# A change to a kernel

A Trainium2 kernel in Tile. Each change is traced through the code before it is run; then its result is given, and at the end why.

## The inputs

From the reference program:

~~~python
D_MODEL = 1024
BATCH = 1
SEQ = 256
DEPTH = 1
CHUNK = 64
LEFT_CHUNKS = 8
BAND = LEFT_CHUNKS + 1
N_HEADS = 16
HEAD_DIM = 64
D_ATTN = N_HEADS * HEAD_DIM
MAX_REL = 128
D_RNN = D_MODEL
N_RG_BLOCKS = 16
RG_BLOCK = D_RNN // N_RG_BLOCKS
CONV_W = 4
RG_C = 8.0
D_FF = ((8 * D_MODEL // 3 + 255) // 256) * 256
IN_COLS = 3 * D_ATTN + 2 * D_RNN + 2 * D_MODEL
EPS = 1e-6
NEG_INF = -1e30
DEPTH_2 = 2
N_A = DEPTH_2 // 2
N_B = DEPTH_2 - N_A
D_FF_2 = ((8 * D_MODEL // 3 + 127) // 128) * 128
FFN_RES_SCALE = 0.5
D_A = 2 * D_MODEL
CHUNK_2 = 128
SGU_GROUPS = 8
SGU_GROUP_DIM = D_A // SGU_GROUPS
SB_HEADS = 16
SB_HEAD_DIM = D_MODEL // SB_HEADS
SB_KV_HEADS = 4
SB_GROUP = SB_HEADS // SB_KV_HEADS
Q_BLOCK = 128
NORM_EPS = 1e-6
LN_EPS = 1e-5
_drawn_inputs = setup_inputs
def setup_inputs(seed=0):
    out = dict(first_inputs(seed))
    for name, value in second_inputs(seed + 1).items():
        if name != "x":
            out[name + "_2"] = value
    return out
def setup_inputs(seed=0):
    import zlib
    import numpy as np
    out = dict(_drawn_inputs(seed))
    spreads = {}
    factors = {'b_merge': 25.842,
     'conv_b': 3.2,
     'b_rg_r': 45.292,
     'b_rg_i': 30.01,
     'ffn_norm_2': 3.855,
     'mix_norm_2': 3.931,
     'a_ln_g_2': 32.289,
     'a_ln_b_2': 32.185,
     'a_b_s_2': 4.838,
     'kv_norm_2': 19.639,
     'final_norm_2': 8.295}
    for name, (base, spread) in spreads.items():
        noise = np.random.default_rng([zlib.crc32(name.encode()), seed]).standard_normal(out[name].shape)
        drawn = base * np.exp(spread * noise) if base else spread * noise
        out[name] = __import__('jax').numpy.asarray(drawn.astype(out[name].dtype))
    for name, factor in factors.items():
        out[name] = (out[name] * factor).astype(out[name].dtype)
    return out
~~~

## The kernel

This version passes the check below. Parts that the changes do not touch are left out, as marked.

~~~python
import numpy as np
import concourse.bacc as bacc
import concourse.bass as bass
import concourse.tile as tile
from concourse import mybir
from concourse.bass_utils import run_bass_kernel_spmd
from concourse.masks import make_identity
F32 = mybir.dt.float32
F32R = mybir.dt.float32r
BF16 = mybir.dt.bfloat16
AF = mybir.ActivationFunctionType
ALU = mybir.AluOpType
AX = mybir.AxisListType.X
PSUM = bass.MemoryType.PSUM
S = 256
D = 1024
FF = 2816
NJ = FF // 128
NEG = -1e30
NB = 8
LA = NB - 1
NRAW = 3
def ffn_plan(n):
    w, o = f"{n}_in", f"{n}_out"
    g = [[("K", w, kp, (0, NJ, 1, NJ + 1)) for kp in pair] for pair in ((0, 1), (2, 3))]
    for kind, i in ffn_order():
        if kind == "G":
            g.append([("A", w, i), ("A", w, NJ + i)])
        else:
            g.append([("R", o, 2 * i), ("R", o, 2 * i + 1)])
    return g
def ffn_order():
    seq, j, r = [("G", 2), ("G", 3), ("G", 4), ("R", 0)], 5, 1
    while j < NJ:
        for _ in range(2):
            if j < NJ:
                seq.append(("G", j))
                j += 1
        seq.append(("R", r))
        r += 1
    return seq + [("R", i) for i in range(r, NJ // 2)]
def kplan(w, cts):
    return [[("K", w, kp, cts) for kp in pair] for pair in ((0, 1), (2, 3))]
def aplan(w, cts):
    return [[("A", w, cts[i]), ("A", w, cts[i + 1])] for i in range(0, len(cts), 2)]
def rplan(w, n):
    return [[("R", w, i), ("R", w, i + 1)] for i in range(0, n, 2)]
O2_ORDER = ((0, 0), (0, 1), (0, 2), (1, 0), (0, 3), (1, 1), (1, 2), (1, 3))
def make_plan():
    g = kplan("w_in", (24, 25, 26, 27)) + aplan("w_in", range(28, 32))
    g += aplan("w_in", range(32, 40))
    g += aplan("w_in", range(48, 56))
    g += aplan("w_in", range(40, 48))
    g += kplan("w_in", (16, 17, 18, 19)) + kplan("w_in", (20, 21, 22, 23))
    g += aplan("w_in", (0, 8)) + rplan("rnn_out", 8)
    for j in range(1, 8):
        g += aplan("w_in", (j, 8 + j))
    g += rplan("attn_out", 8)
    g += kplan("w_o", (0, 1, 2, 3)) + kplan("w_o", (4, 5, 6, 7))
    g += ffn_plan("f0")
    g += ffn_plan("f1")
    for c in range(4):
        g += kplan("a_in", tuple(16 + 4 * c + i for i in range(4)))
    g += aplan("a_in", range(16)) + rplan("a_out", 16)
    g += ffn_plan("f2")
    g += ffn_plan("f3")
    g += kplan("kv", (0, 1, 2, 3))
    g += aplan("q2", range(8))
    o = [("K", "o2", kp, tuple(range(4 * half, 4 * half + 4))) for half, kp in O2_ORDER]
    g += [[o[i], o[i + 1]] for i in range(0, 8, 2)]
    g += ffn_plan("f4")
    return g
PLAN = make_plan()
PARAMS = [
    ("norm_mix_g", 8), ("conv_w", 32), ("conv_b", 8), ("b_r", 8), ("b_i", 8), ("lam", 8),
    ("b_merge", 16), ("norm_ffn_g", 8), ("final_norm_g", 8), ("ffn_norm", 32), ("mix_norm", 16),
    ("ln_g", 16), ("ln_b", 16), ("kv_norm", 8), ("final_norm", 8),
]
OFF = {}
NPAR = 0
for _n, _c in PARAMS:
    OFF[_n] = NPAR
    NPAR += _c
class Builder:
    def __init__(self, tc, dram, pools):
        self.tc, self.nc, self.dram = tc, tc.nc, dram
        self.cp, self.rawp, self.hlp, self.accp, self.wkp = pools
        self.ci = 0
        self.preps = 0
        self.loads = 0
        self.raw = {}
        self.hl = {}
        self.gens = []
        self.R = None
        self.rcol = None
    @property
    def gi(self):
        return self.ci // 2
    def take(self):
        h, l = self.hl.pop(self.ci)
        spec = PLAN[self.ci // 2][self.ci % 2]
        self.ci += 1
        return h, l, spec
    def sb(self, name, shape, dt=F32):
        return self.cp.tile(shape, dt, tag=name, name=name)
    def wk(self):
        return self.wkp.tile([128, 2, 256], F32, tag="wk", name="wk")
    def acc(self):
        return self.accp.tile([128, 2, 256], F32, tag="acc", name="acc")
    def load(self):
        g = self.loads
        if g >= len(PLAN):
            return
        self.loads += 1
        self.raw[g] = self.rawp.tile([128, 2048], F32, tag="raw", name="raw")
        self.nc.sync.dma_start(self.raw[g], self.dram["w"][g])
        if g == 4:
            self.nc.sync.dma_start(self.gw, self.dram["gates"])
    def prep(self, pieces=1):
        n = self.preps
        g, c = divmod(n, 2)
        if g >= len(PLAN):
            return
        self.preps += 1
        nc = self.nc
        raw = self.raw[g][:, c * 1024:(c + 1) * 1024]
        h = self.hlp.tile([128, 1024], F32R, tag="h", name="h")
        l = self.hlp.tile([128, 1024], F32R, tag="l", name="l")
        w = 1024 // pieces
        for i in range(pieces):
            s = slice(i * w, (i + 1) * w)
            nc.scalar.activation(h[:, s], raw[:, s], AF.Copy)
            nc.vector.tensor_tensor(l[:, s], raw[:, s], h[:, s].bitcast(F32), op=ALU.subtract)
        self.hl[n] = (h, l)
        if c == 1:
            del self.raw[g]
            if self.loads < g + 1 + NRAW:
                self.load()
    def spawn(self, gen):
        self.gens.append(gen)
    def start(self, gen):
        next(gen)
        self.gens.append(gen)
    def refill(self, most=2):
        ahead = LA if self.ci > 12 else 4
        for _ in range(most):
            if self.preps < self.ci + ahead:
                self.prep()
    def rounds(self, n=2):
        for _ in range(n):
            keep = []
            for g in self.gens:
                try:
                    next(g)
                    keep.append(g)
                except StopIteration:
                    pass
            self.gens = keep
    def drain(self):
        while self.gens:
            self.rounds(1)
    def group(self, kinds, emit, mid=None, end=None, fills=(2, 2)):
        g = self.gi
        assert tuple(c[0:2] for c in PLAN[g]) == kinds, (g, PLAN[g], kinds)
        for c, hook in ((0, mid), (1, end)):
            emit(c, *self.take())
            if hook:
                hook()
            self.rounds()
            self.refill(fills[c])
    def mm(self, out, lhsT, rhs, start, stop):
        self.nc.tensor.matmul(out, lhsT, rhs, start=start, stop=stop, skip_group_check=True)
    def mm3(self, out, wh, wl, xh, xl, start, stop):
        self.mm(out, wh, xh, start, False)
        self.mm(out, wh, xl, False, False)
        self.mm(out, wl, xh, False, stop)
    def pe_k(self, h, l, kp, xs, outs):
        XH, XL = xs
        order = [(kk, o) for kk in range(2) for o in range(4)]
        if kp == 3:
            order = [(kk, o) for o in range(4) for kk in range(2)]
        for kk, o in order:
            k = 2 * kp + kk
            s = slice(kk * 512 + o * 128, kk * 512 + o * 128 + 128)
            self.mm3(outs[o], h[:, s], l[:, s], XH[:, k, :], XL[:, k, :],
                     start=(k == 0 and o % 2 == 0), stop=(k == 7))
    def pe_a(self, h, l, xs, out, first):
        XH, XL = xs
        for k in range(8):
            s = slice(k * 128, k * 128 + 128)
            self.mm3(out, h[:, s], l[:, s], XH[:, k, :], XL[:, k, :], start=(first and k == 0), stop=(k == 7))
    def pe_r(self, h, l, zh, zl, accs, first, last):
        for o in range(8):
            s = slice(o * 128, o * 128 + 128)
            self.mm3(accs[o // 2][:, o % 2, :], h[:, s], l[:, s], zh, zl,
                     start=(first and o % 2 == 0), stop=last)
    def pe_nat(self, h, l, kp, xs, banks):
        XH, XL = xs
        for kk in range(2):
            k = 2 * kp + kk
            s = slice(kk * 512, kk * 512 + 512)
            for t in range(2):
                ts = slice(t * 128, t * 128 + 128)
                out = banks[t].rearrange("p a b -> p (a b)")
                self.mm(out, XH[:, k, ts], h[:, s], k == 0, False)
                self.mm(out, XH[:, k, ts], l[:, s], False, False)
                self.mm(out, XL[:, k, ts], h[:, s], False, k == 7)
    def par(self, name, i, n=1):
        return self.P[:, OFF[name] + i:OFF[name] + i + n]
    def split_h(self, p, src, g, xs):
        for f in range(2):
            k = 2 * p + f
            self.nc.scalar.activation(xs[0][:, k, :], src[p][:, f, :], AF.Copy, scale=self.par(*g(k)))
    def split_l(self, p, src, g, xs):
        for f in range(2):
            k = 2 * p + f
            self.nc.vector.scalar_tensor_tensor(
                xs[1][:, k, :], src[p][:, f, :], self.par(*g(k)), xs[0][:, k, :].bitcast(F32),
                op0=ALU.mult, op1=ALU.subtract)
    def squares(self, src, dst):
        nc = self.nc
        for p in range(4):
            nc.scalar.activation(dst[p], src[p], AF.Square)
        for p in range(1, 4):
            nc.vector.tensor_tensor(dst[0], dst[0], dst[p], op=ALU.add)
        nc.vector.tensor_tensor(dst[0][:, 0, :], dst[0][:, 0, :], dst[0][:, 1, :], op=ALU.add)
    def stat_mm(self, acc, st, col, first):
        for t in range(2):
            self.mm(st[:, 0, col + t:col + t + 1], acc[:, 0, t * 128:(t + 1) * 128], self.ones[:, 0:1], first and t == 0, True)
    def rpow(self, dst, src):
        self.nc.gpsimd.tensor_tensor(dst, src, self.mhalf[:, 0:src.shape[1]], op=ALU.pow)
    def bcast_mm(self, bank, half, col, start):
        for t in range(2):
            self.mm(bank[:, half, t * 128:(t + 1) * 128], col[:, t:t + 1].to_broadcast([128, 128]), self.ident,
                    start and t == 0, True)
    def stats_a(self, pool=None, kv=False):
        nc = self.nc
        self.st = (pool or self.acc)()
        self.R, self.rcol = (self.Rkv, self.rckv) if kv else (self.Rt, self.rc)
        self.stat_mm(self.sq[0], self.st, 0, True)
        nc.vector.tensor_scalar(self.v2, self.st[:, 0, 0:2], 1.0 / D, 1e-6, op0=ALU.mult, op1=ALU.add)
        self.rpow(self.rcol, self.v2)
    def stats_b(self):
        self.bcast_mm(self.st, 1, self.rcol, False)
        self.nc.scalar.activation(self.R, self.st[:, 1, :], AF.Copy)
    def Rpair(self):
        return self.R.unsqueeze(1).to_broadcast([128, 2, 256])
    def mulR(self, dst, bank):
        self.nc.vector.tensor_tensor(dst, bank, self.Rpair(), op=ALU.mult)
    def hl_split(self, src, zh, zl):
        self.nc.scalar.activation(zh, src, AF.Copy)
        self.nc.vector.tensor_tensor(zl, src, zh.bitcast(F32), op=ALU.subtract)
    def resid(self, p, bank, scale):
        if scale == 1.0:
            self.nc.vector.tensor_tensor(self.X[p], bank, self.X[p], op=ALU.add)
        else:
            self.nc.vector.scalar_tensor_tensor(self.X[p], bank, scale, self.X[p], op0=ALU.mult, op1=ALU.add)
    def setup(self):
        nc, dram = self.nc, self.dram
        self.P = self.sb("par", [128, 224])[:, 0:NPAR]
        self.X = [self.sb(f"x{p}", [128, 2, 256]) for p in range(4)]
        self.XS = (self.sb("xh", [128, 8, 256], F32R), self.sb("xl", [128, 8, 256], F32R))
        self.RR = [self.sb(f"rr{i}", [128, 8, 256], F32R) for i in range(4)]
        self.SA = self.sb("sa", [128, 2080])[:, 0:8 * 259]
        self.SL = {c: self.sb("s" + c, [128, 2048]) for c in "bcdfgh"}
        self.ident = self.sb("ident", [128, 128])
        self.ones = self.sb("ones", [128, 128])
        self.mhalf = self.sb("mhalf", [128, 2])
        self.Rt = self.sb("rt", [128, 256])
        self.R1 = self.sb("r1t", [128, 256])
        self.Rkv = self.sb("rkv", [128, 256])
        self.rckv = self.sb("rckv", [128, 16])[:, 0:2]
        self.v2 = self.sb("v2", [128, 2])
        self.rc = self.sb("rc", [128, 2])
        self.tiny = self.sb("tiny", [128, 1])
        self.c8 = self.sb("c8", [128, 8])
        self.nc8 = self.sb("nc8", [128, 8])
        self.half = self.sb("half", [128, 24])
        self.sq = self.view("b", 4)
        nc.scalar.dma_start(self.P, dram["par"])
        x_load = lambda p: nc.sync.dma_start(self.X[p], dram["x"][:, 2 * p:2 * p + 2, :])
        for f in range(2):
            nc.sync.dma_start(self.X[0][:, f, :], dram["x"][:, f, :])
        self.warm_up()
        for g in range(2):
            t = self.rawp.tile([128, 2048], F32, tag="raw", name="raw")
            for c in range(2):
                if 2 * g + c:
                    x_load(2 * g + c)
                n = 512 if 2 * g + c == 0 else 1024
                for o in range(c * 1024, (c + 1) * 1024, n):
                    nc.sync.dma_start(t[:, o:o + n], dram["w"][g, :, o:o + n])
            self.raw[g] = t
# ... lines 294 to 300 left out
    def warm_up(self):
        nc = self.nc
        nc.vector.memset(self.SL["c"][:, 0:64], 0.0)
        junk = self.SL["c"][:, 0:64].bitcast(BF16)
        bank = self.wk()
        for _ in range(40):
            self.mm(bank[:, 0, 0:128], junk, junk, True, True)
        nc.scalar.preload_act_table_set("exp_and_others")
    def view(self, c, n):
        t = self.SL[c]
        w = 2048 // n
        return [t[:, i * w:(i + 1) * w].rearrange("p (a b) -> p a b", b=256) for i in range(n)]
    def start_k(self, kinds, outs, fills=((2, 2), (2, 2))):
        for gi in range(2):
            self.group(kinds, lambda c, h, l, s: self.pe_k(h, l, s[2], self.XS, outs), fills=fills[gi])
    def block1(self):
        nc, dram = self.nc, self.dram
        SA, SL, RR = self.SA, self.SL, self.RR
# ... lines 319 to 333 left out
        w = ("A", "w_in")
        b = [self.wk(), self.wk()]
        self.start_k((("K", "w_in"),) * 2, [b[0][:, 0, :], b[0][:, 1, :], b[1][:, 0, :], b[1][:, 1, :]])
        def xr_ev(bank, p):
            self.mulR(xr[:, 2 * p:2 * p + 2, 3:259], bank)
            yield
        def a_group(dst_ev, first=None, hold=False):
            bank = self.wk()
            self.group((w, w), lambda c, h, l, s: self.pe_a(h, l, self.XS, bank[:, c, :], c == 0), mid=first,
                       end=None if hold else lambda: self.spawn(dst_ev(bank)))
            return bank
        b.append(a_group(None, self.stats_a, hold=True))
        def first():
            self.stats_b()
            for p in range(3):
                self.spawn(xr_ev(b[p], p))
        a_group(lambda bk: xr_ev(bk, 3), first)
        self.spawn(self.lru(xr, xc, rt, it, gr, gb, ga, gw))
        def mul_ev(dst, p):
            def f(bank):
                self.mulR(dst[:, 2 * p:2 * p + 2, :], bank)
                yield
            return f
# ... lines 357 to 362 left out
        V = SL["c"].rearrange("p (t c) -> p t c", c=1024)
        for cg in range(2):
            banks = [self.wk(), self.wk()]
            def v_ev(banks=banks, cg=cg):
                for t in range(2):
                    nc.scalar.activation(V[:, t, cg * 512:(cg + 1) * 512], banks[t].rearrange("p a b -> p (a b)"),
                                         AF.Copy, scale=self.rcol[:, t:t + 1])
                    yield
# ... lines 371 to 375 left out
        PT = self.carve("b", 1024, 2, 384) + self.carve("d", 1536, 1, 384) + self.carve("f", 1536, 1, 384)
# ... lines 377 to 379 left out
        OH, OL = RR[2], RR[3]
        def att(j, bank, s_alloc, t_alloc):
# ... lines 382 to 391 left out
            for h in range(2):
                ps = s_alloc().rearrange("p a b -> p (a b)")
                sps.append(ps)
                r = slice(64 * h, 64 * h + 64)
                self.mm(ps[:, 0:128], q[r, 0, 0:128], q[r, 1, 0:128], True, True)
                self.mm(ps[:, 128:384], q[r, 0, 128:256], q[r, 1, :], False, True)
            ss = [sS[(2 * j + h) % 4] for h in range(2)]
            sm = [small[:, (2 * j + h) % 4, :] for h in range(2)]
            def bias_add(h):
                nc.vector.scalar_tensor_tensor(ss[h], sps[h][:, 0:384], 0.125, bt[:, h, :], op0=ALU.mult, op1=ALU.add)
            def maxes(h):
                nc.vector.tensor_reduce(sm[h][:, 0:1], ss[h][:, 0:128], AX, ALU.max, negate=True)
                nc.vector.tensor_reduce(sm[h][:, 1:2], ss[h][:, 128:384], AX, ALU.max, negate=True)
            def exps(h):
                nc.scalar.activation(ss[h][:, 0:128], ss[h][:, 0:128], AF.Exp, bias=sm[h][:, 0:1],
                                     accum_out=sm[h][:, 2:3])
                nc.scalar.activation(ss[h][:, 128:384], ss[h][:, 128:384], AF.Exp, bias=sm[h][:, 1:2],
                                     accum_out=sm[h][:, 3:4])
            def norm(h):
                nc.vector.reciprocal(sm[h][:, 4:6], sm[h][:, 2:4])
                nc.vector.tensor_scalar(ss[h][:, 0:128], ss[h][:, 0:128], sm[h][:, 4:5], None, op0=ALU.mult)
                nc.scalar.activation(ss[h][:, 128:384], ss[h][:, 128:384], AF.Copy, scale=sm[h][:, 5:6])
# ... lines 414 to 437 left out
            yield
            ob = self.wk()
            for kt in range(2):
                for h in range(2):
                    r = slice(64 * h, 64 * h + 64)
                    hc = slice((2 * j + h) * 64, (2 * j + h) * 64 + 64)
                    self.mm(ob[r, 0, kt * 128:256], V[:, kt, hc], pts[h][:, kt * 256:kt * 128 + 256], kt == 0, kt == 1)
            self.hl_split(ob[:, 0, :], OH[:, j, :], OL[:, j, :])
            yield
        def qk_group(j):
            pool = self.wk if j in (0, 6, 7) else self.acc
            bank = self.wk()
            self.group((w, w), lambda c, h, l, s: self.pe_a(h, l, self.XS, bank[:, c, :], c == 0),
                       end=lambda: self.start(att(j, bank, pool, pool)),
                       fills=(0, 2))
# ... lines 453 to 458 left out
        def yb_ev():
            for p in range(4):
                sl = slice(2 * p, 2 * p + 2)
                nc.vector.scalar_tensor_tensor(gb[:, sl, :], gb[:, sl, :], 1.0, accs[p], op0=ALU.add, op1=ALU.mult)
                if p % 2:
                    yield
# ... lines 465 to 468 left out
        MH, ML = RR[0], RR[1]
        for r in range(3):
            self.group((("R", "attn_out"),) * 2,
                       lambda c, h, l, s: self.pe_r(h, l, OH[:, s[2], :], OL[:, s[2], :], accs2, s[2] == 0, False))
        def merge(p):
            sl = slice(2 * p, 2 * p + 2)
            nc.vector.scalar_tensor_tensor(ga[:, sl, :], ga[:, sl, :], 1.0, accs2[p], op0=ALU.add, op1=ALU.mult)
            nc.vector.tensor_tensor(ga[:, sl, :], ga[:, sl, :], gb[:, sl, :], op=ALU.add)
            nc.scalar.activation(MH[:, sl, :], ga[:, sl, :], AF.Copy)
        def merge_l(p):
            sl = slice(2 * p, 2 * p + 2)
            nc.vector.tensor_tensor(ML[:, sl, :], ga[:, sl, :], MH[:, sl, :].bitcast(F32), op=ALU.subtract)
# ... lines 481 to 483 left out
        for half in range(2):
            b = [self.wk(), self.wk()]
            outs = [b[0][:, 0, :], b[0][:, 1, :], b[1][:, 0, :], b[1][:, 1, :]]
            def fin(b=b, half=half):
                for i in range(2):
                    p = 2 * half + i
                    self.resid(p, b[i], 0.5)
                    self.split_h(p, self.X, gf, self.XS)
                for i in range(2):
                    self.split_l(2 * half + i, self.X, gf, self.XS)
            for gi in range(2):
                self.group((("K", "w_o"),) * 2,
                           lambda c, h, l, s: self.pe_k(h, l, s[2], (MH, ML), outs),
                           end=fin if gi else None)
        self.squares(self.X, self.sq)
    def carve(self, c, off, n, w):
        return [self.SL[c][:, off + i * w:off + (i + 1) * w] for i in range(n)]
    def lru(self, xr, xc, rt, it, gr, gb, ga, gw):
        nc, P = self.nc, self.par
        SA, SL, RR = self.SA, self.SL, self.RR
        A2 = SA[:, 0:2048]
        def conv(k):
            nc.scalar.activation(xc[:, k, :], xr[:, k, 0:256], AF.Identity, bias=P("conv_b", k), scale=P("conv_w", k))
            for j in range(1, 4):
                nc.vector.scalar_tensor_tensor(xc[:, k, :], xr[:, k, j:j + 256], P("conv_w", 8 * j + k), xc[:, k, :],
                                               op0=ALU.mult, op1=ALU.add)
        def c_const():
            lam = P("lam", 0, 8)
            t = self.sb("lamt", [128, 4, 8])
            ng, u, q, s = (t[:, i, :] for i in range(4))
            nc.vector.tensor_scalar(ng, lam, -1.0, None, op0=ALU.mult)
            nc.vector.tensor_tensor(u, ng, lam, op=ALU.max)
            nc.scalar.activation(u, u, AF.Exp, scale=-1.0)
            nc.vector.tensor_scalar(q, u, 2.0, None, op0=ALU.add)
            nc.vector.reciprocal(q, q)
            nc.vector.tensor_tensor(s, u, q, op=ALU.mult)
            nc.vector.tensor_tensor(q, s, s, op=ALU.mult)
            nc.vector.tensor_scalar(u, q, 1.0 / 15, 1.0 / 13, op0=ALU.mult, op1=ALU.add)
            for d in (11, 9, 7, 5, 3, 1):
                nc.vector.tensor_tensor(u, u, q, op=ALU.mult)
                nc.vector.tensor_scalar(u, u, 1.0 / d, None, op0=ALU.add)
            nc.vector.tensor_tensor(u, u, s, op=ALU.mult)
            nc.vector.tensor_scalar(ng, ng, 0.0, None, op0=ALU.max)
            nc.vector.scalar_tensor_tensor(u, u, 2.0, ng, op0=ALU.mult, op1=ALU.add)
            nc.vector.tensor_scalar(self.c8, u, 8.0, None, op0=ALU.mult)
            nc.vector.tensor_scalar(self.nc8, u, -8.0, None, op0=ALU.mult)
        c_const()
        nc.vector.tensor_scalar(self.half[:, 0:8], P("b_i", 0, 8), 0.5, None, op0=ALU.mult)
        nc.vector.tensor_scalar(self.half[:, 8:24], P("b_merge", 0, 16), 0.5, None, op0=ALU.mult)
        yield
        for k in range(4):
            conv(k)
            yield
            yield
        for p in range(4):
            banks = [self.acc(), self.acc()]
            for wi in range(2):
                for f in range(2):
                    self.mm(banks[wi][:, f, :], gw[:, wi * 8 + 2 * p + f, :], xc[:, 2 * p + f, :], f == 0, True)
            if p < 2:
                conv(2 * p + 4)
            yield
            for f in range(2):
                k = 2 * p + f
                nc.scalar.activation(rt[:, k, :], banks[0][:, f, :], AF.Sigmoid, bias=P("b_r", k))
            yield
            if p < 2:
                conv(2 * p + 5)
            yield
            for f in range(2):
                k = 2 * p + f
                nc.scalar.activation(it[:, k, :], banks[1][:, f, :], AF.Tanh, bias=self.half[:, k:k + 1], scale=0.5)
            yield
            sl = slice(2 * p, 2 * p + 2)
            nc.vector.scalar_tensor_tensor(it[:, sl, :], it[:, sl, :], 1.0, xc[:, sl, :], op0=ALU.add, op1=ALU.mult)
        yield
        tt, aa = xc, rt
        for k in range(8):
            nc.scalar.activation(tt[:, k, :], rt[:, k, :], AF.Tanh, scale=self.c8[:, k:k + 1])
            if k % 2:
                yield
        for k in range(8):
            nc.scalar.activation(aa[:, k, :], rt[:, k, :], AF.Exp, scale=self.nc8[:, k:k + 1])
            if k % 2:
                yield
        for i in range(2):
            s = slice(i * 1024, (i + 1) * 1024)
            nc.scalar.activation(A2[:, s], SL["c"][:, s], AF.Square)
            yield
            nc.vector.scalar_tensor_tensor(SL["b"][:, s], A2[:, s], 1.0, SL["b"][:, s], op0=ALU.add, op1=ALU.mult)
            yield
        for i in range(2):
            s = slice(i * 1024, (i + 1) * 1024)
            nc.scalar.activation(SL["b"][:, s], SL["b"][:, s], AF.Sqrt, bias=self.tiny)
            yield
            nc.vector.scalar_tensor_tensor(SL["d"][:, s], SL["d"][:, s], 0.5, SL["b"][:, s], op0=ALU.mult, op1=ALU.mult)
            yield
        hh = A2.rearrange("p (a b) -> p a b", b=256)
        for k in range(8):
            nc.vector.tensor_tensor_scan(hh[:, k, :], aa[:, k, :], it[:, k, :], 0.0, op0=ALU.mult, op1=ALU.add)
            if k % 2:
                sl = slice(k - 1, k + 1)
                nc.scalar.activation(gr[:, sl, :], gr[:, sl, :], AF.Gelu_apprx_tanh)
                yield
        for p in range(4):
            sl = slice(2 * p, 2 * p + 2)
            nc.vector.tensor_tensor(hh[:, sl, :], hh[:, sl, :], gr[:, sl, :], op=ALU.mult)
            yield
# ... lines 592 to 599 left out
    def tail_group(self, name, ks, zf, accs, fin, fin_l):
# ... lines 601 to 604 left out
        for p in range(4):
            for o in (2 * p, 2 * p + 1):
                for i, k in enumerate(ks):
                    s = slice(o * 128, o * 128 + 128)
                    zh, zl = zf(k)
                    self.mm3(accs[p][:, o % 2, :], hl[i][0][:, s], hl[i][1][:, s], zh, zl, start=False, stop=(i == 1))
            fin(p)
            if p:
# ... lines 613 to 616 left out
    def ffn(self, n, fin, fin_l, stats=None, nat=False, more=None):
        nc = self.nc
        a, r = ("A", f"{n}_in"), ("R", f"{n}_out")
        HH, HL = self.RR[0], self.RR[1]
        tmp = [self.SA[:, i * 512:(i + 1) * 512].rearrange("p (a b) -> p a b", b=256) for i in range(4)]
        def ev(j, bank):
# ... lines 623 to 633 left out
            yield
        b = [self.wk(), self.wk()]
        self.start_k((("K", f"{n}_in"),) * 2, [b[0][:, 0, :], b[0][:, 1, :], b[1][:, 0, :], b[1][:, 1, :]],
                     ((2, 2), (0, 0)) if more else ((2, 2), (2, 2)))
        sa, sbb = stats or (self.stats_a, self.stats_b)
        def first():
            sbb()
            for j in range(3):
                self.spawn(ev(j, b[j]))
        accs = None
        for kind, i in ffn_order():
            if kind == "G":
                bank = self.wk()
                if i == 2:
                    b.append(bank)
                self.group((a, a), lambda c, h, l, s: self.pe_a(h, l, self.XS, bank[:, c, :], c == 0),
                           mid={2: sa, 3: first}.get(i), fills=(0, 1) if more and i < 4 else (2, 2),
                           end=more if i == 2 else lambda: self.spawn(ev(i, bank)))
            elif i < NJ // 2 - 1:
                if accs is None:
                    accs = self.ffn_accs(nat)
                self.group((r, r), lambda c, h, l, s: (self.pe_rn if nat else self.pe_r)(
                    h, l, HH[:, s[2] % 8, :], HL[:, s[2] % 8, :], accs, not nat and s[2] == 0, False))
        zf = lambda k: (HH[:, k % 8, :], HL[:, k % 8, :])
        if nat:
# ... lines 659 to 661 left out
    def ffn_accs(self, nat):
        accs = [self.acc() for _ in range(4)]
        if nat:
            for b in range(4):
                t, cg = divmod(b, 2)
                for i in range(4):
                    k = 4 * cg + i
                    self.mm(accs[b][:, i // 2, (i % 2) * 128:(i % 2) * 128 + 128],
                            self.X[k // 2][:, k % 2, t * 128:(t + 1) * 128], self.ident, i == 0, False)
        return accs
    def pe_rn(self, h, l, zh, zl, accs, first, last, banks=range(4)):
        for b in banks:
            t, cg = divmod(b, 2)
            out = accs[b].rearrange("p a b -> p (a b)")
            s, ts = slice(cg * 512, cg * 512 + 512), slice(t * 128, t * 128 + 128)
            self.mm(out, zh[:, ts], h[:, s], first, False)
            self.mm(out, zh[:, ts], l[:, s], False, False)
            self.mm(out, zl[:, ts], h[:, s], False, last)
    def tail_nat(self, name, ks, zf, accs, fin):
        g = self.gi
        assert [c[:3] for c in PLAN[g]] == [("R", name, k) for k in ks]
        hl = [self.take()[:2] for c in range(2)]
        self.rounds(1)
        for b in range(4):
            for i, k in enumerate(ks):
                self.pe_rn(hl[i][0], hl[i][1], *zf(k), accs, False, i == 1, (b,))
            fin(b, accs[b])
    def boundary(self, scale, g, xs=None):
        xs = xs or self.XS
        def fin(p, bank):
            self.resid(p, bank, scale)
            self.split_h(p, self.X, g, xs)
        def fin_l(p):
            self.split_l(p, self.X, g, xs)
        return fin, fin_l
    def block2(self):
        nc, dram, P = self.nc, self.dram, self.par
        SA, SL, RR = self.SA, self.SL, self.RR
        XG = self.view("c", 4)
        def fin(p, bank):
            self.resid(p, bank, 1.0)
            for f in range(2):
                k = 2 * p + f
                nc.vector.tensor_scalar(XG[p][:, f, :], self.X[p][:, f, :], P("final_norm_g", k), None, op0=ALU.mult)
            self.split_h(p, XG, lambda k: ("ffn_norm", k), self.XS)
        def fin_l(p):
            self.split_l(p, XG, lambda k: ("ffn_norm", k), self.XS)
        self.ffn("f0", fin, fin_l)
        sq2 = self.view("d", 4)
        self.squares(self.X, self.sq)
        self.squares(XG, sq2)
        r1c = self.sb("r1c", [128, 2])
        s2 = self.sb("s2", [128, 4])
        def early():
            self.st = self.acc()
            self.R, self.rcol = self.Rt, self.rc
            self.stat_mm(self.sq[0], self.st, 0, True)
            nc.vector.tensor_scalar(self.v2, self.st[:, 0, 0:2], 1.0 / D, 1e-6, op0=ALU.mult, op1=ALU.add)
            self.rpow(r1c, self.v2)
        def sa():
            st2 = self.acc()
            self.stat_mm(sq2[0], st2, 2, True)
            nc.vector.tensor_tensor(s2[:, 2:4], st2[:, 0, 2:4], r1c, op=ALU.mult)
            nc.vector.tensor_tensor(s2[:, 2:4], s2[:, 2:4], r1c, op=ALU.mult)
            nc.vector.tensor_scalar(s2[:, 2:4], s2[:, 2:4], 1.0 / D, 1e-6, op0=ALU.mult, op1=ALU.add)
            self.rpow(s2[:, 0:2], s2[:, 2:4])
            nc.vector.tensor_tensor(self.rc, s2[:, 0:2], r1c, op=ALU.mult)
        def sbb():
            self.stats_b()
            st1 = self.acc()
            self.bcast_mm(st1, 0, r1c, True)
            nc.scalar.activation(self.R1, st1[:, 0, :], AF.Copy)
            def mat():
                for _ in range(24):
                    yield
                for p in range(4):
                    nc.vector.tensor_tensor(self.X[p], XG[p], self.R1.unsqueeze(1).to_broadcast([128, 2, 256]),
                                            op=ALU.mult)
                    yield
                    yield
            self.spawn(mat())
        fin, fin_l = self.boundary(0.5, lambda k: ("mix_norm", k))
        self.ffn("f1", fin, fin_l, stats=(early, sbb), more=sa)
        self.squares(self.X, self.sq)
        fin, fin_l = self.boundary(1.0, lambda k: ("ffn_norm", 8 + k))
        self.sgu(fin, fin_l)
        self.squares(self.X, self.sq)
        KX = (RR[2], RR[3])
        fin, fin_l = self.boundary(0.5, lambda k: ("ffn_norm", 16 + k))
        self.ffn("f2", fin, fin_l)
        self.squares(self.X, self.sq)
        def kv_split():
            for p in range(4):
                self.split_h(p, self.X, lambda k: ("kv_norm", k), KX)
                yield
                self.split_l(p, self.X, lambda k: ("kv_norm", k), KX)
                yield
        def sb3():
            self.stats_b()
            self.spawn(kv_split())
        fin, fin_l = self.boundary(0.5, lambda k: ("mix_norm", 8 + k))
        self.ffn("f3", fin, fin_l, stats=(lambda: self.stats_a(kv=True), sb3))
        self.squares(self.X, self.sq)
        Kt = SL["c"][:, 0:512].rearrange("p (a b) -> p a b", b=256)
        Vt = SL["c"][:, 512:1024].rearrange("p (t c) -> p t c", c=256)
        kb, vb = self.acc(), self.acc()
        def kv_emit(c, h, l, s):
            kp = s[2]
            XH, XL = KX
            for kk in range(2):
                k = 2 * kp + kk
                for o in range(2):
                    sl = slice(kk * 512 + o * 128, kk * 512 + o * 128 + 128)
                    self.mm3(kb[:, o, :], h[:, sl], l[:, sl], XH[:, k, :], XL[:, k, :], k == 0 and o == 0, k == 7)
                sl = slice(kk * 512 + 256, kk * 512 + 512)
                for t in range(2):
                    ts = slice(t * 128, t * 128 + 128)
                    self.mm(vb[:, t, :], XH[:, k, ts], h[:, sl], k == 0 and t == 0, False)
                    self.mm(vb[:, t, :], XH[:, k, ts], l[:, sl], False, False)
                    self.mm(vb[:, t, :], XL[:, k, ts], h[:, sl], False, k == 7)
        for gi in range(2):
            self.group((("K", "kv"),) * 2, kv_emit)
        def kv_ev(R=self.R, rcol=self.rcol):
            nc.vector.tensor_tensor(Kt, kb, R.unsqueeze(1).to_broadcast([128, 2, 256]), op=ALU.mult)
            for t in range(2):
                nc.scalar.activation(Vt[:, t, :], vb[:, t, :], AF.Copy, scale=rcol[:, t:t + 1])
            yield
# ... lines 789 to 794 left out
        self.ss = self.sb("ss", [128, 2, 2])
        self.ffn("f4", self.final_bank, None, nat=True)
        assert not self.gens
    def final_bank(self, b, bank):
# ... lines 799 to 817 left out
    def sgu(self, fin, fin_l):
        nc, dram, P = self.nc, self.dram, self.par
        SA, SL, RR = self.SA, self.SL, self.RR
# ... lines 821 to 833 left out
        def row_sums():
            nc.gpsimd.dma_start(bs, dram["bs"].partition_broadcast(128))
            wsf = ws.rearrange("p g t -> p (g t)")
            bk = [self.wk().rearrange("p a b -> p (a b)") for _ in range(2)]
            for i in range(2):
                self.mm(bk[i], self.ones, wsf[:, i * 512:(i + 1) * 512], True, True)
            for i in range(2):
                nc.scalar.activation(rs[:, i * 512:(i + 1) * 512], bk[i], AF.Copy)
# ... lines 842 to 849 left out
            sl = slice(cg * 512, (cg + 1) * 512)
            for t in range(2):
                nc.scalar.activation(vg[t][:, sl], banks[t].rearrange("p a b -> p (a b)"), AF.Gelu_apprx_tanh,
                                     scale=self.rcol[:, t:t + 1])
            yield
            for t in range(2):
                nc.vector.bn_stats(st6[:, t, cg, :], vg[t][:, sl])
            yield
            if cg == 3:
                for t in range(2):
                    nc.vector.bn_aggr(mv[:, t, :], st6[:, t, :, :])
                nc.vector.tensor_scalar(self.v2, mv[:, :, 1:2].rearrange("p a b -> p (a b)"), 1e-5, None, op0=ALU.add)
                self.rpow(rstd, self.v2)
                yield
                for q in range(4):
                    s = slice(q * 512, (q + 1) * 512)
                    for t in range(2):
                        nc.vector.tensor_scalar(vg[t][:, s], vg[t][:, s], mv[:, t, 0:1], rstd[:, t:t + 1],
                                                op0=ALU.subtract, op1=ALU.mult)
                    yield
        for cg in range(4):
            banks = [self.acc(), self.acc()]
            for gi in range(2):
                def mid():
                    if cg == 0 and gi == 0:
                        return
                    if cg == 1 and gi == 0:
                        self.stats_b()
                        self.spawn(row_sums())
                self.group((("K", "a_in"),) * 2, lambda c, h, l, s: self.pe_nat(h, l, s[2], self.XS, banks), mid=mid)
            if cg == 0:
                self.stats_a(self.wk)
            self.spawn(v_ev(banks, cg))
        a = ("A", "a_in")
        def u_ev(bank, p):
            d = u[p // 4][:, 2 * (p % 4):2 * (p % 4) + 2, :]
            self.mulR(d, bank)
            yield
            nc.scalar.activation(d, d, AF.Gelu_apprx_tanh)
            yield
        UH, UL = (RR[0], RR[1]), (RR[2], RR[3])
        def mix(p):
            bank = self.wk()
            for f in range(2):
                c = 2 * p + f
                for t in range(2):
                    self.mm(bank[:, f, t * 128:(t + 1) * 128], vg[t][:, c * 128:(c + 1) * 128], ws[:, p, :],
                            f == 0 and t == 0, True)
            yield
            d = tmp[p % 2]
            for f in range(2):
                c = 2 * p + f
                nc.vector.scalar_tensor_tensor(
                    d[:, f, :].rearrange("p (n t) -> p n t", t=128), bank[:, f, :].rearrange("p (n t) -> p n t", t=128),
                    P("ln_g", c), e1[:, c, :].unsqueeze(1).to_broadcast([128, 2, 128]), op0=ALU.mult, op1=ALU.add)
            uu = u[p // 4][:, 2 * (p % 4):2 * (p % 4) + 2, :]
            nc.vector.tensor_tensor(d, d, uu, op=ALU.mult)
            i = 2 * (p % 4)
            self.hl_split(d, UH[p // 4][:, i:i + 2, :], UL[p // 4][:, i:i + 2, :])
            yield
        for p in range(8):
            bank = self.wk()
            def end():
                self.spawn(u_ev(bank, p))
                if p >= 2:
                    self.spawn(mix(p - 2))
            self.group((a, a), lambda c, h, l, s: self.pe_a(h, l, self.XS, bank[:, c, :], c == 0), end=end)
        accs = [self.acc() for _ in range(4)]
        for r in range(7):
            def mid2():
                if r < 2:
                    self.spawn(mix(6 + r))
            self.group((("R", "a_out"),) * 2,
                       lambda c, h, l, s: self.pe_r(h, l, UH[s[2] // 8][:, s[2] % 8, :], UL[s[2] // 8][:, s[2] % 8, :],
                                                    accs, s[2] == 0, False), mid=mid2)
        self.drain()
        self.tail_group("a_out", (14, 15), lambda k: (UH[1][:, k % 8, :], UL[1][:, k % 8, :]), accs,
                        lambda p: fin(p, accs[p]), fin_l)
    def stick(self, Kt, Vt, fin, fin_l):
        nc = self.nc
        SL, RR = self.SL, self.RR
        q = SL["d"].rearrange("p (a b) -> p a b", b=256)
        flat = lambda t: t.rearrange("p a b -> p (a b)")
        two = lambda c: [v.rearrange("p (h c) -> p h c", h=2) for v in self.carve(c, 0, 2, 768)]
        t1, sp, ex = two("f"), two("g"), two("h")
        sh, sl = ([flat(r)[:, i * 1024:(i + 1) * 1024].rearrange("p (h c) -> p h c", h=2) for i in range(2)]
                  for r in RR[2:4])
        OH, OL = RR[0], RR[1]
        a = ("A", "q2")
        mask2 = self.maskb.unsqueeze(1).to_broadcast([128, 2, 128])
        ends = lambda v, w: v.rearrange("p (b t) -> p b t", t=128)[:, 0:w:w - 1, :]
        rows = [slice(64 * h, 64 * h + 64) for h in range(2)]
        zs = {}
        def scores(T):
            kp, i = T // 4, T % 2
            pool = self.acc if T % 3 == 1 else self.wk
            z = zs[T] = [flat(pool()) for _ in range(2)]
            for h, r in enumerate(rows):
                self.mm(z[h][:, 0:256], Kt[r, kp, 0:128], q[r, T, :], True, False)
            for h, r in enumerate(rows):
                self.mm(z[h][:, 256:384], Kt[r, kp, 128:256], q[r, T, 128:256], False, False)
            for h in range(2):
                self.mm(ends(z[h][:, 0:384], 3), self.identb, mask2, False, False)
            for h in range(2):
                nc.scalar.activation(t1[i][:, h, :], z[h][:, 0:384], AF.Abs)
            nc.scalar.activation(t1[i], t1[i], AF.Exp, scale=-1.0)
            nc.scalar.activation(t1[i], t1[i], AF.Ln, bias=1.0)
        def softplus(T):
            i, z = T % 2, zs[T]
            for h in range(2):
                nc.vector.scalar_tensor_tensor(sp[i][:, h, :], z[h][:, 0:384], 0.0, t1[i][:, h, :], op0=ALU.max, op1=ALU.add)
            nc.vector.tensor_copy(sh[i][:, :, 128:512], sp[i])
            nc.vector.tensor_tensor(sl[i][:, :, 128:512], sp[i], sh[i][:, :, 128:512].bitcast(F32), op=ALU.subtract)
        def sums(T):
            i, z = T % 2, zs[T]
            for n, s in enumerate((sh[i], sl[i])):
                for h in range(2):
                    self.mm(z[h][:, 0:384], self.ntri, s[:, h, 128:512], False, False)
                for h in range(2):
                    self.mm(z[h][:, 0:256].rearrange("p (b t) -> p b t", t=128), self.nones, ends(s[:, h, :], 4),
                            False, n == 1)
            for h in range(2):
                nc.scalar.activation(ex[i][:, h, :], z[h][:, 0:384], AF.Exp)
        def values(T):
            kp, i = T // 4, T % 2
            ob = zs[T][0][:, 0:256]
            for kt in range(2):
                for h, r in enumerate(rows):
                    hc = slice((2 * kp + h) * 64, (2 * kp + h) * 64 + 64)
                    self.mm(ob[r, kt * 128:256], Vt[:, kt, hc], ex[i][:, h, kt * 256:kt * 128 + 256], kt == 0, kt == 1)
            nc.scalar.activation(OH[:, T, :], ob, AF.Copy)
        def values_l(T):
            ob = zs.pop(T)[0][:, 0:256]
            nc.vector.tensor_tensor(OL[:, T, :], ob, OH[:, T, :].bitcast(F32), op=ALU.subtract)
        def q_ev(bank, p):
            nc.vector.scalar_tensor_tensor(q[:, 2 * p:2 * p + 2, :], bank, 0.125, self.Rpair(), op0=ALU.mult, op1=ALU.mult)
            yield
        self.stats_a(self.wk)
        at = lambda f, T: f(T) if 0 <= T < 8 else None
        ob = [None, None]
        wo = [None, None]
        def q_work(T):
# ... lines 992 to 994 left out
            for half in range(2):
                for k in range(4 * half, 4 * half + 4):
                    s = slice(k * 128, k * 128 + 128)
                    self.mm3(ob[0][:, T % 2, :], h[:, s], l[:, s], self.XS[0][:, k, :], self.XS[1][:, k, :],
                             start=(T % 2 == 0 and k == 0), stop=(k == 7))
                if half and T % 2:
                    self.spawn(q_ev(ob[0], T // 2))
                    self.rounds(1)
# ... lines 1003 to 1005 left out
        def o_work(half, kp):
            h, l, spec = self.take()
            assert spec[:3] == ("K", "o2", kp)
            if kp == 0:
                wo[half] = [self.acc(), self.acc()] if half == 0 else [self.wk(), self.wk()]
            for kk in range(2):
                k = 2 * kp + kk
                for o in range(4):
                    s = slice(kk * 512 + o * 128, kk * 512 + o * 128 + 128)
                    self.mm3(wo[half][o // 2][:, o % 2, :], h[:, s], l[:, s], OH[:, k, :], OL[:, k, :],
                             start=(k == 0 and o % 2 == 0), stop=(k == 7))
                if kk and kp == 3:
                    for i in range(2):
                        fin(2 * half + i, wo[half][i])
# ... lines 1020 to 1024 left out
        def steps():
            for T in range(8):
                yield from q_work(T)
            for half, kp in O2_ORDER:
                yield from o_work(half, kp)
# ... lines 1030 to 1049 left out
    def stick_consts(self):
# ... lines 1051 to 1053 left out
        t = [self.SL["g"][:, i * 128:(i + 1) * 128] for i in range(2)]
        self.identb = self.sb("identb", [128, 128], BF16)
        self.maskb = self.sb("maskb", [128, 128], BF16)
        nc.gpsimd.memset(t[0], -1.0)
        nc.vector.tensor_copy(self.nones, t[0])
        make_identity(nc, self.identb)
        nc.gpsimd.affine_select(out=t[1], in_=t[0], pattern=[[-1, 128]], compare_op=ALU.is_ge, fill=0.0,
                                base=0, channel_multiplier=1)
# ... lines 1062 to 1065 left out
def build(tc, dram):
    with tc.manual_schedule(), \
            tc.tile_pool(name="const", bufs=1) as cp, \
            tc.tile_pool(name="raw", bufs=NRAW) as rawp, \
            tc.tile_pool(name="hl", bufs=NB) as hlp, \
            tc.tile_pool(name="accp", bufs=4, space=PSUM) as accp, \
            tc.tile_pool(name="wkp", bufs=4, space=PSUM) as wkp:
# ... lines 1073 to 1078 left out
def stick_order():
    cols = []
    for T in range(8):
        kp, t = divmod(T, 4)
        for h in (2 * kp * 4 + t, (2 * kp + 1) * 4 + t):
            cols.extend(range(h * 64, h * 64 + 64))
    return np.array(cols)
# ... lines 1086 to 1109 left out
def lay_params(i):
    src = {
        "norm_mix_g": i["norm_mix_g"], "conv_w": i["conv_w"], "conv_b": i["conv_b"], "b_r": i["b_rg_r"],
        "b_i": i["b_rg_i"], "lam": i["rg_lambda"], "b_merge": i["b_merge"], "norm_ffn_g": i["norm_ffn_g"],
        "final_norm_g": i["final_norm_g"], "ffn_norm": i["ffn_norm_2"], "mix_norm": i["mix_norm_2"],
        "ln_g": i["a_ln_g_2"], "ln_b": i["a_ln_b_2"], "kv_norm": i["kv_norm_2"], "final_norm": i["final_norm_2"],
    }
    return np.ascontiguousarray(
        np.concatenate([np.asarray(src[n]).reshape(c, 128) for n, c in PARAMS], 0).T)
def lay_bias(table):
    t = np.arange(128)
    d0 = t[:, None] - t[None, :]
    d1 = d0 + 128
    idx = np.concatenate([d0, d1, d0], 1)
    idx = np.clip(idx, -128, 128) + 128
    b = np.asarray(table)[:, idx]
    return np.ascontiguousarray(b.reshape(8, 2, 128, 384).transpose(0, 2, 1, 3))
def lay_gates(wr, wi):
    out = np.zeros((128, 16, 128), np.asarray(wr).dtype)
    for n, w in enumerate((np.asarray(wr), np.asarray(wi))):
        for k in range(8):
            out[0:64, n * 8 + k, 0:64] = w[2 * k]
            out[64:128, n * 8 + k, 64:128] = w[2 * k + 1]
    return out
def lay_tokens(x):
    return np.ascontiguousarray(np.asarray(x).reshape(S, 8, 128).transpose(2, 1, 0))
def kernel(**inputs):
# ... lines 1137 to 1146 left out
    }
    nc = bacc.Bacc("TRN2", target_bir_lowering=False, num_devices=1)
    dram = {n: nc.dram_tensor(n, a.shape, mybir.dt.from_np(a.dtype), kind="ExternalInput").ap()
            for n, a in arrays.items()}
    dram["out"] = nc.dram_tensor("out", (S, D), F32, kind="ExternalOutput").ap()
# ... lines 1152 to 1156 left out
~~~

## The check

Each version is built for the chip and then run in the instruction-level simulator with its race detector on. The run must end, and the outputs must be finite and agree with the reference within bounds. A version can fail by a data race, a semaphore race, a deadlock, NaN or inf, wrong values, a read of memory that it has not written, or a refusal by the build. The simulator fills memory that was never written with NaN and refuses most reads of bytes that still belong to an earlier tile. Tile gives a tile its slot at its first write; tiles of one tag take their slots in the order in which the code first writes them, while other ready work may be reordered; a deadlock over slots is found when the kernel is built. The race detector takes semaphore waits and drains, with what follows from them, as order. Queue order serves between TensorE's matmuls and transposes, except in the row-tile case below; on another engine it does not order a compute instruction's write after an earlier compute instruction's read, whatever the distance. It also counts as data races, when nothing orders them, two engines on one PSUM bank and 32-partition quadrant, reads included; two matmuls from different row tiles of one tiling mode into one bank and quadrant; and two Pool instructions in which different Q7 cores both read or both write the same 16 partitions, the cores being counted from each operand's start partition. A wait on an engine's compute instruction covers its earlier compute instructions. Most reads of SBUF or PSUM bytes last written under another tensor's name are refused, padding included.

## Change 1, to the kernel above

~~~diff
--- before.py
+++ after.py
@@ -93,6 +93,7 @@
         self.gens = []
         self.R = None
         self.rcol = None
+        self.due = False
     @property
     def gi(self):
         return self.ci // 2
@@ -186,6 +187,9 @@
                      start=(k == 0 and o % 2 == 0), stop=(k == 7))
     def pe_a(self, h, l, xs, out, first):
         XH, XL = xs
+        if first and self.due:
+            self.nudge(out[:, 0:32])
+            self.due = False
         for k in range(8):
             s = slice(k * 128, k * 128 + 128)
             self.mm3(out, h[:, s], l[:, s], XH[:, k, :], XL[:, k, :], start=(first and k == 0), stop=(k == 7))
@@ -233,6 +237,8 @@
         for t in range(2):
             self.mm(bank[:, half, t * 128:(t + 1) * 128], col[:, t:t + 1].to_broadcast([128, 128]), self.ident,
                     start and t == 0, True)
+    def nudge(self, out):
+        self.mm(out, self.identb[0:64, :], self.identb[0:64, 0:32], False, True)
     def stats_a(self, pool=None, kv=False):
         nc = self.nc
         self.st = (pool or self.acc)()
@@ -242,6 +248,7 @@
         self.rpow(self.rcol, self.v2)
     def stats_b(self):
         self.bcast_mm(self.st, 1, self.rcol, False)
+        self.nudge(self.st[:, 0, 64:96])
         self.nc.scalar.activation(self.R, self.st[:, 1, :], AF.Copy)
     def Rpair(self):
         return self.R.unsqueeze(1).to_broadcast([128, 2, 256])
@@ -540,6 +547,7 @@
             for wi in range(2):
                 for f in range(2):
                     self.mm(banks[wi][:, f, :], gw[:, wi * 8 + 2 * p + f, :], xc[:, 2 * p + f, :], f == 0, True)
+            self.due = p == 3
             if p < 2:
                 conv(2 * p + 4)
             yield
@@ -730,6 +738,7 @@
             self.stats_b()
             st1 = self.acc()
             self.bcast_mm(st1, 0, r1c, True)
+            self.nudge(st1[:, 1, 0:32])
             nc.scalar.activation(self.R1, st1[:, 0, :], AF.Copy)
             def mat():
                 for _ in range(24):
@@ -895,6 +904,8 @@
                 for t in range(2):
                     self.mm(bank[:, f, t * 128:(t + 1) * 128], vg[t][:, c * 128:(c + 1) * 128], ws[:, p, :],
                             f == 0 and t == 0, True)
+            if p == 7:
+                self.nudge(self.wk()[:, 0, 0:32])
             yield
             d = tmp[p % 2]
             for f in range(2):
~~~

### Trace

1. Hunks in order.
   - `__init__`: adds the flag `self.due`.
   - `pe_a`: if `first and self.due`, calls `self.nudge(out[:, 0:32])` ahead of the k loop, on a new `wk` bank, then clears the flag.
   - `nudge`: one matmul, lhsT `identb[0:64, :]` (K=64, M=128), rhs `identb[0:64, 0:32]`, output [128, 32], start False.
   - `stats_b`: nudge into `st[:, 0, 64:96]`, before the ACT copy of half 1.
   - `lru`: `self.due = p == 3` after each gate matmul set.
   - `sbb`: nudge into `st1[:, 1, 0:32]`.
   - `mix`: at p == 7, nudge into a fresh `wk` tile that nothing else uses.

2. Operands. Both inputs are bf16 in SBUF and start at partition 0. The output is fp32 in one bank, 32 columns, 128 partitions. `identb` is a [128, 128] tile from `stick_consts`, filled by `make_identity`. The call site of `stick_consts` is left out, so whether it precedes the first `stats_b` cannot be read here; nothing is concluded from it.

3. `stats_b`: does start False pick up stale data? `stat_mm(..., 0, True)` issues `first and t == 0`, which clears the written-bits of the whole bank on four quadrants and sets columns 0 and 1. `bcast_mm` sets columns 256 to 511. Columns 64 to 95 are still clear, so the nudge overwrites. Nothing reads them: `v2` takes `[:, 0, 0:2]` and R takes half 1.

4. Does that nudge collide with the ACT read of the same bank? `self.nc.scalar.activation(self.R, self.st[:, 1, :], ...)` follows it in code on the same tile, and Tile serialises same-bank accesses of two engines. The earlier DVE read of columns 0:2 feeds `rpow`, whose result feeds `bcast_mm`, issued before the nudge. Ordered.

5. `sbb`: `bcast_mm(st1, 0, r1c, True)` starts the bank with t = 0, columns 0 to 127, clearing its bits; t = 1 sets 128 to 255. The nudge at flat columns 256 to 287 overwrites, and the copy takes half 0 only. This one is harmless.

6. Row tiles. The nudge sits in row tile 0 of the 64-row mode. `att` issues `q[r, ...]` with r = 0:64 and 64:128, so row tile 64 is in use for h = 1. Can the `due` nudge meet it in one bank? Such a `ps` tile is read over 0:384 by `bias_add` on DVE; a new tile in that slot waits for that read, which waited for the matmul. The next writers after the nudge in `pe_a` have K = 128, another mode. After `mix(7)` the next `wk` users are the K = 128 banks of `ffn("f2")`. No row-tile race appears.

7. `due` by trips: p = 0, 1, 2 set False; p = 3 sets True. The next `pe_a` with `first` true (c == 0) takes the nudge; c == 1 never does. That bank is `self.wk()`, and the nudge becomes its first write, so the slot is assigned there.

8. What does start False do on that bank? Nothing has started the new tile: the `start=(first and k == 0)` matmul comes after. The `wk` pool has 4 slots and many tiles have passed through: `warm_up`, the `b` banks, the `a_group` banks and the V banks. For a slot last held by one of those full banks, columns 0 to 31 were written by matmuls and their bits stay set, since evacuation by ACT or DVE does not change them. The Trainium skill's PSUM page states that a matmul without `first_mm` accumulates where the bit is set. So the nudge adds to, and therefore reads, bytes that still belong to the earlier tile.

9. Does the following start matmul close it? It overwrites the values, so no wrong number reaches q or k. It does not undo the read. A simulator that follows the bits and refuses a read of an earlier tile's bytes stops at the nudge, unless it does not treat accumulation as such a read.

10. `mix(7)` repeats the pattern: `self.wk()` is a fresh tile whose only access is the start-False nudge. Its slot previously held a `u_ev` or `mix` bank, both full 512 columns written by matmuls, so bits are set and the old bytes are read again. The result is unused.

11. Slots: the extra `wk` tile is released after its single PE access, which waits on nothing later, so no cycle over slots arises.

12. Weighing. The cleared-bank nudges in `stats_b` and `sbb` look safe, and no race or deadlock shows. The `due` nudge comes first among the faults: an accumulation onto another tile's PSUM bytes; `mix(7)` follows. The forecast is a refused stale read. The remaining doubt is whether accumulation counts as a read, since the numbers would otherwise agree.

Verdict before the run: it reads memory that it has not written, or goes out of bounds (chance of passing: 35 in 100).

### Result

The version read memory that it had not written, or went out of bounds.

~~~text
RuntimeError: Attempt to read data for psum tensor wk_956 (id: 21) accessed memory that's potentially conflicting with
  - wk_645 (line 108, 
~~~

## Trying a fix

Step 8 found it: `wk_956` is likely the `pe_a` bank taken while `due` is set, and `wk_645` an earlier `wk` tile in its slot; the message is cut after line 108. A repair can start both fresh banks, step 10's in `mix(7)` included.

~~~diff
--- before.py
+++ after.py
@@ -189,5 +189,5 @@
         XH, XL = xs
         if first and self.due:
-            self.nudge(out[:, 0:32])
+            self.nudge(out[:, 0:32], True)
             self.due = False
         for k in range(8):
@@ -238,6 +238,6 @@
             self.mm(bank[:, half, t * 128:(t + 1) * 128], col[:, t:t + 1].to_broadcast([128, 128]), self.ident,
                     start and t == 0, True)
-    def nudge(self, out):
-        self.mm(out, self.identb[0:64, :], self.identb[0:64, 0:32], False, True)
+    def nudge(self, out, start=False):
+        self.mm(out, self.identb[0:64, :], self.identb[0:64, 0:32], start, True)
     def stats_a(self, pool=None, kv=False):
         nc = self.nc
@@ -906,5 +906,5 @@
                             f == 0 and t == 0, True)
             if p == 7:
-                self.nudge(self.wk()[:, 0, 0:32])
+                self.nudge(self.wk()[:, 0, 0:32], True)
             yield
             d = tmp[p % 2]
~~~

With start True each of the two nudges clears its bank's written-bits and overwrites, so no old byte is read. In `pe_a` the k = 0 matmul starts the bank again, and in `mix(7)` nothing reads the result. The nudges in `stats_b` and `sbb` keep start False, which protects the columns already written there. No tile is added. What remains is a row-tile race that the refused read may have hidden, since each nudge has K = 64. Chance of passing: 77 in 100.

The patched version passed the check.

The pass confirms that starting both banks removes the refused read, and shows no row-tile race. It does not show which call made `wk_956`, nor test either call alone; no chip was used. The patch cures the fault and gives up nothing. The forecast's "which protects the columns already written there" is false: a start clears written-bits, not data, and the printed lines accumulate no further on those columns.

## Why change 1 failed

The deciding rule, from the Trainium skill's PSUM page, is that a matmul without `first_mm` adds where the written-bit is set, and reads or writes by other engines do not clear it. Before the change, the printed matmuls into these `wk` banks opened them with a start.

By the printed lines a chip's results would not be harmed: `pe_a`'s first matmul restarts its bank, and the `mix` tile is never read. Not run on a chip.

The trace in hindsight. The forecast was right, and by the right cause. Steps 8 and 9 decided it. Two details are false, without weight for the verdict: step 8 counts the V banks among the tiles that had passed through the slots, and step 9 takes the nudged bank for one of q or k. By the plan and the printed yields (groups counted from 0; the calls of groups 4 to 15 are in left-out lines), `lru` is spawned after group 3 and takes four steps a group, so it reaches p == 3 in group 9; the nudge then falls on a bank of the `A` groups ahead of group 16, where the V banks begin, and ahead of every q and k group. The result settles step 12's doubt: accumulating onto an earlier tile's bytes counts as a read. Step 12's ranking of the `pe_a` call before `mix(7)` is not confirmed, since the message gives no call site; the patched version starts both. Step 2 rightly left open where `stick_consts` is called; the pass in the simulator shows no unwritten read of `identb`.

To carry over. When a matmul is added as the first write of a freshly allocated PSUM tile, check that it has start True, or that the written-bits are known to be clear where it writes: a later start that rewrites the same columns fixes the values but not the accumulation onto the slot's earlier owner.
